# A change to a kernel

A Trainium2 kernel in Tile. Each change is traced through the code before it is run; then its result is given, and at the end why.

## The inputs

From the reference program:

~~~python
D_MODEL = 2048
BATCH = 1
SEQ = 512
DEPTH = 1
DEC_BATCH = 8
DEC_SEQ = 4
PAST_LEN = 2048
PAGE_SIZE = 128
HEAD_DIM = 64
D_CONV = D_MODEL // 2
N_HEADS = (D_MODEL // 2) // HEAD_DIM
D_ATTN = N_HEADS * HEAD_DIM
D_MIX = D_CONV + D_ATTN
CONV_A_WIDTH = 31
DIL_PATTERNS = ((128, 1), (512, 4), (2048, 16))
WIN_MAX = max(w for w, _ in DIL_PATTERNS)
ROPE_THETA = 10000.0
D_FF = 5632
FFN_CONV_WIDTH = 3
EPS = 1e-6
NEG_INF = -1e30
kernel_name = 'hymba_conformer_dilated_convffn_step'
_drawn_inputs = setup_inputs
def setup_inputs(seed: int = 0) -> dict:
    key = jax.random.key(seed)
    ks = jax.random.split(key, 26)
    def nrm(k, shape, s):
        return jax.random.normal(k, shape, jnp.float32) * s
    wb = min(WIN_MAX, PAST_LEN)
    L = DEPTH
    return {
        'x_prompt': nrm(ks[0], (BATCH, SEQ, D_MODEL), 1.0),
        'x_sample': nrm(ks[1], (DEC_BATCH, DEC_SEQ, D_MODEL), 1.0),
        'cache_win_k': nrm(ks[2], (L, DEC_BATCH, wb, N_HEADS, HEAD_DIM), 1.0),
        'cache_win_v': nrm(ks[3], (L, DEC_BATCH, wb, N_HEADS, HEAD_DIM), 1.0),
        'state_conv_a': nrm(ks[4], (L, DEC_BATCH, CONV_A_WIDTH - 1, D_CONV), 0.5),
        'state_ffn_conv': nrm(ks[5], (L, DEC_BATCH, FFN_CONV_WIDTH - 1, 2 * D_FF), 0.5),
        'c_prompt': nrm(ks[6], (BATCH, D_MODEL), 1.0),
        'c_sample': nrm(ks[7], (DEC_BATCH, D_MODEL), 1.0),
        'norm_mix_g': 1.0 + nrm(ks[8], (L, D_MODEL), 0.02),
        'norm_ffn_g': 1.0 + nrm(ks[9], (L, D_MODEL), 0.02),
        'w_ada': nrm(ks[10], (L, D_MODEL, 6 * D_MODEL), 0.5 * D_MODEL ** -0.5),
        'b_ada': nrm(ks[11], (L, 6 * D_MODEL), 0.02),
        'w_in': nrm(ks[12], (L, D_MODEL, 2 * D_CONV + 3 * D_ATTN), D_MODEL ** -0.5),
        'conv_a_w': nrm(ks[13], (L, CONV_A_WIDTH, D_CONV), CONV_A_WIDTH ** -0.5),
        'conv_a_b': nrm(ks[14], (L, D_CONV), 0.02),
        'ln_a_g': 1.0 + nrm(ks[15], (L, D_CONV), 0.02),
        'ln_a_b': nrm(ks[16], (L, D_CONV), 0.02),
        'q_norm_g': 1.0 + nrm(ks[17], (L, HEAD_DIM), 0.02),
        'k_norm_g': 1.0 + nrm(ks[18], (L, HEAD_DIM), 0.02),
        'w_out': nrm(ks[19], (L, D_MIX, D_MODEL), D_MIX ** -0.5),
        'w_up': nrm(ks[20], (L, D_MODEL, 2 * D_FF), D_MODEL ** -0.5),
        'ffn_conv_w': nrm(ks[21], (L, FFN_CONV_WIDTH, 2 * D_FF), FFN_CONV_WIDTH ** -0.5),
        'ffn_conv_b': nrm(ks[22], (L, 2 * D_FF), 0.02),
        'w_down': nrm(ks[23], (L, D_FF, D_MODEL), D_FF ** -0.5),
    }
def setup_inputs(seed=0):
    import zlib
    import numpy as np
    out = dict(_drawn_inputs(seed))
    spreads = {}
    factors = {'norm_mix_g': 2.77,
     'norm_ffn_g': 2.921,
     'conv_a_b': 8.0,
     'ln_a_g': 8.0,
     'ln_a_b': 8.0,
     'q_norm_g': 8.0,
     'k_norm_g': 2.839,
     'ffn_conv_b': 8.0}
    for name, (base, spread) in spreads.items():
        noise = np.random.default_rng([zlib.crc32(name.encode()), seed]).standard_normal(out[name].shape)
        drawn = base * np.exp(spread * noise) if base else spread * noise
        out[name] = __import__('jax').numpy.asarray(drawn.astype(out[name].dtype))
    for name, factor in factors.items():
        out[name] = (out[name] * factor).astype(out[name].dtype)
    return out
~~~

## The kernel

This version passes the check below. Parts that the changes do not touch are left out, as marked.

~~~python
from collections import deque
from contextlib import ExitStack
from functools import partial
from itertools import chain
import numpy as np
import concourse.bass as bass
import concourse.tile as tile
from concourse import mybir
F32 = mybir.dt.float32
F32R = mybir.dt.float32r
AF = mybir.ActivationFunctionType
ALU = mybir.AluOpType
AX = mybir.AxisListType
PSUM = bass.MemoryType.PSUM
P = 128
D = 2048
KT = D // P
SEQ = 512
DB = 8
DT = 4
HALF = 272
HP = 256
HS = 16
N_HEADS = 16
HD = 64
NP = N_HEADS // 2
DC = 1024
CT = DC // P
W_CONV = 31
D_FF = 5632
FT = D_FF // P
UT = 2 * FT
PAST = 2048
EPS = 1e-6
NEG = -1e30
PATTERNS = ((128, 1), (512, 4), (2048, 16))
NOLD = 896
NKEY = NOLD + DB * DT
USEG = 2 + SEQ
UW = USEG + DB * (2 + DT)
UN = UW - 2
CHUNK = 4
NCHUNK = FT // CHUNK
RAW_W = 3
RAW_S = 4
W_BUFS = 5
T_BUFS = 4
QKR = 4
XB = 1
RATE = 2.4
FRATE = 4
TAPS = 3
SIDE2 = 4
PLAN = "h1 a2 h2 a3 h3 a4 h4 a5 h5 a6 a7 h6 m s q7 n v7"
RAW_G = 4
Q = 8
YM = 3
PLAIN = 3
NFIRST = 8
FIRST = ((0, 1), (1, 1), (2, 2), (4, 2), (6, 2), (8, 2), (10, 2), (12, 2), (14, 2))
ADA_STAGES = ([(k, 16 + k, n) for k, n in FIRST] + [(32, 36, 4), (40, 44, 4)] +
              [(48 + k, 64 + k, 4) for k in (0, 4, 8, 12)] + [(80, 84, 4), (88, 92, 4)])
VISITS = ([(f % CHUNK, f + 1 - min(f + 1, CHUNK), min(f + 1, CHUNK), 0 if f == CHUNK else None)
# ... lines 64 to 67 left out
OFF_IDENT, OFF_ONES, OFF_BLK = 0, 128, 256
OFF_HMASK = 384
C_SMALL = 392
C_ROPE = 2 * 2 * HALF
C_PM = 4 * P
C_SM = NKEY
def sample_positions():
    pos = np.arange(PAST)
    keep = (pos >= PAST - 512) | (pos % 16 < DT)
    return pos[keep]
def log_mult(delta):
    m = np.zeros(delta.shape, np.int64)
    for window, dil in PATTERNS:
        m += (delta >= 0) & (delta <= window) & (delta % dil == 0)
    return np.where(m > 0, 8.0 * np.log(np.maximum(m, 1)), NEG).astype(np.float32)
def token_positions():
    s = np.tile(PAST + np.arange(DT), DB // 2)
    return np.concatenate([np.arange(256), s, np.arange(256, 512), s])
def constants():
# ... lines 87 to 96 left out
    rope = np.concatenate([np.tile(cos, (4, 1)), np.tile(np.concatenate([-sin, sin]), (2, 1))], axis=1)
# ... lines 98 to 106 left out
def build(ctx, tc, A):
    nc = tc.nc
    def pool(name, bufs=1, space=None, side=None, to=ctx):
        kw = {"name": name, "bufs": bufs}
        if space is not None:
            kw["space"] = space
        if side is not None:
            kw["side"] = side
        return to.enter_context(tc.tile_pool(**kw))
# ... lines 116 to 123 left out
    def f32(p, shape, name, **kw):
        return p.tile(shape, F32, name=name, **kw)
    def main_ps():
        return ps_main.tile([P, 2, 512], F32, name="acc")
    def halves(t):
        return t[:, :, 0:HALF]
    def pv(t):
        return t[:, :, 0:HP]
    def sv(t):
        return t[:, :, HP:HALF]
    def sv4(t):
        return t[:, :, HP:HALF].rearrange("p c (b t) -> p c b t", t=DT)
    def strided(view, dims):
        return bass.AP(view.tensor, view.offset, [list(view.ap[0])] + dims)
    def per_batch(ap):
        return ap.rearrange("p (c b o) -> p c b o", c=2, o=1).broadcast_to([P, 2, DB // 2, DT])
# ... lines 140 to 162 left out
    def raw_tile():
        return rs.tile([P, 1024], F32, name="raw_s", bufs=RAW_S)
    def load_w(src):
        raw = wp.tile([P, 1024], F32, name="raw_w", bufs=RAW_W)
        ins = nc.sync.dma_start(raw, src).ins
        return raw.rearrange("p (u a m) -> p u a m", u=2, m=P), ins
    def split_w(r3):
        hi = wp.tile([P, 4, P], F32R, name="whi", bufs=3)
        lo = wp.tile([P, 4, P], F32R, name="wlo", bufs=3)
        pace[0] = split(hi, lo, r3)
        return hi, lo
    def at(x, k):
        return [t[:, k] for t in x]
    def mm3(out, whi, wlo, xhi, xlo, start, stop):
        prods = ((whi, xhi), (whi, xlo), (wlo, xhi))
        for i, (w, x) in enumerate(prods):
            for c in range(2):
                nc.tensor.matmul(out[:, c, 0:HALF], lhsT=w, rhs=x[c],
                                 start=start and i == 0, stop=stop and i == 2)
    def mm_unit(out, src, xhi, xlo, k0, start, stop):
        raw, ins = load_w(src)
        for u in range(2):
            hi, lo = split_w(raw[:, u])
            tick(TAPS)
            for a in range(4):
                k = 4 * u + a
                mm3(out, hi[:, a, :], lo[:, a, :], at(xhi, k0 + k), at(xlo, k0 + k),
                    start and k == 0, stop and k == 7)
        return ins
    def mm_pair_unit(outs, src, xhi, xlo, k0, start, stop):
        raw, _ = load_w(src)
        for u in range(2):
            hi, lo = split_w(raw[:, u])
            for a in range(4):
                k = 2 * u + a // 2
                mm3(outs[a % 2], hi[:, a, :], lo[:, a, :], at(xhi, k0 + k), at(xlo, k0 + k),
                    start and k == 0, stop and k == 3)
    def run(*gens):
        for g in gens:
            for _ in g:
                pass
# ... lines 204 to 208 left out
    def tick(n):
        credit[0] = min(credit[0] + n, len(background))
        while credit[0] >= 1:
            credit[0] -= 1
            with tc.issue_after(pace[0]):
                background.popleft()()
    def interleave(main, side, rate):
        due = 0.0
        for n, _ in enumerate(main):
            if n % 2:
                next(pend[0], None)
            due += rate
            while due >= 1.0:
                due -= 1.0
                next(side, None)
    def ada_loads(s, get):
        n = ADA_STAGES[s][2]
        for i in range(KT * n // 4):
            t = get()
            nc.sync.dma_start(t, A[f"w_ada{s}"][i])
            yield t
    def behind(ins, rest):
        with tc.issue_after(ins):
            rest()
    def ada_stage(psp, tmp, s, loaded=None, banks=None):
# ... lines 234 to 236 left out
        ps = banks[0] if banks is not None else psp.tile([P, 512], F32, name="x", bufs=XB)
        loaded = loaded or ada_loads(s, raw_tile)
        def unit(i, t, first, last):
            for k in range(per):
                kt = per * i + k
                for j in range(groups):
                    c = w * (groups * k + j)
                    ins = nc.tensor.matmul(ps[32 * j:32 * j + 9, 0:w], lhsT=silc[:, kt, :], rhs=t[:, c:c + w],
                                           start=first and k == 0, stop=last and k == per - 1).ins
            return ins
# ... lines 247 to 257 left out
        st = tmp.tile([P, 256], F32, name="ast", bufs=1)
# ... lines 259 to 262 left out
        pt = banks[1] if banks is not None else psp.tile([P, 512], F32, name="m")
# ... lines 264 to 267 left out
        for u, t0 in enumerate((t_a, t_b)):
            nc.vector.tensor_tensor(
# ... lines 270 to 272 left out
                op=ALU.add)
    def scale_fold(base, gains, k0, n):
        m = modT[:, base + k0:base + k0 + n, :]
        nc.vector.scalar_tensor_tensor(
            m, m, 1.0, gains[:, k0:k0 + n].rearrange("p (k o) -> p k o", o=1).broadcast_to([P, n, 9]),
            op0=ALU.add, op1=ALU.mult)
    def wtile(tmp):
        return tmp.tile([P, 2, HALF], F32, name="w", bufs=W_BUFS)
    def newton(dst, r, v, tmp, add, mul):
        a = wtile(tmp)
        nc.vector.scalar_tensor_tensor(a, v, add, r, op0=ALU.add, op1=ALU.mult)
        nc.vector.scalar_tensor_tensor(a, a, mul, r, op0=ALU.mult, op1=ALU.mult)
        nc.vector.scalar_tensor_tensor(dst, a, 1.5, r, op0=ALU.add, op1=ALU.mult)
    def rstd_from(ps, n, tmp, dst):
        r = wtile(tmp)
        nc.scalar.activation(r, halves(ps), AF.Ln, bias=eps_t[:, 0:1], scale=1.0 / n)
        nc.scalar.activation(r, r, AF.Exp, scale=-0.5)
        newton(dst, r, halves(ps), tmp, n * EPS, -0.5 / n)
    def sumsq(acc, src, tmp, first):
        if first:
            nc.scalar.activation(acc, src, AF.Square)
        else:
            sq = wtile(tmp)
            nc.scalar.activation(sq, src, AF.Square)
            nc.vector.tensor_tensor(acc, acc, sq, op=ALU.add)
    def ones_sum(ps, w, src, start=True, stop=True):
        for c in range(2):
            nc.tensor.matmul(ps[:, c, 0:HALF], lhsT=w, rhs=src[:, c, :], start=start, stop=stop)
    def modulated(xk, rstd, sc, sh, hi, lo, xn):
        nc.vector.tensor_tensor(xn, xk, rstd, op=ALU.mult)
        nc.scalar.activation(pv(xn), pv(xn), AF.Identity, bias=modT[:, sh, 0:1], scale=modT[:, sc, 0:1])
        nc.vector.tensor_tensor(sv4(xn), sv4(xn), per_batch(modT[:, sc, 1:9]), op=ALU.mult)
        nc.vector.tensor_tensor(sv4(xn), sv4(xn), per_batch(modT[:, sh, 1:9]), op=ALU.add)
        if hi is None:
            return
        for c in range(2):
            split(hi[c], lo[c], xn[:, c])
    def gated_add(dst, ps, gate, tmp):
        nc.vector.scalar_tensor_tensor(pv(dst), pv(ps), modT[:, gate, 0:1], pv(dst),
                                       op0=ALU.mult, op1=ALU.add)
        t = tmp.tile([P, 2, HS], F32, name="tg", bufs=2)
        nc.vector.tensor_tensor(t.rearrange("p c (b t) -> p c b t", t=DT), sv4(ps),
                                per_batch(modT[:, gate, 1:9]), op=ALU.mult)
        nc.vector.tensor_tensor(sv(dst), sv(dst), t, op=ALU.add)
    pinned = [False]
    def pin(ins):
        return tc.keep_in_program_order(ins) if pinned[0] else ins
    def split(hi, lo, src):
        pin(nc.scalar.copy(hi, src))
        return pin(nc.vector.tensor_tensor(lo, src, hi.bitcast(F32), op=ALU.subtract)).ins
    def hl_tiles():
        return tuple(zip(*(hl_half(c) for c in range(2))))
    def hl_half(c):
        return [hlp.tile([P, KT, HALF], F32R, name=f"h{n}{c}") for n in ("hi", "lo")]
    def half_tile():
        return halfp.tile([P, 8, 2, HALF], F32, name="half")
# ... lines 329 to 344 left out
    def qkr_tile():
        return wk.tile([P, 2, HALF], F32, name="qkr", bufs=QKR)
# ... lines 347 to 358 left out
        ins = nc.scalar.activation(sq, xh[k // 8][:, k % 8], AF.Square).ins
# ... lines 360 to 362 left out
    with tc.issue_after(ins):
        nc.scalar.dma_start(rope, A["c_rope"])
        nc.scalar.dma_start(pm, A["c_pm"])
    def first_tile(t, blocks, k0, n):
        ps = main_ps()
        for a, (hi, lo) in enumerate(blocks):
            mm3(ps, hi, lo, xhi_k(k0 + a), xlo_k(k0 + a), a == 0, a == n - 1)
        if k0 == 0:
            nc.scalar.copy(part[:, t], halves(ps))
        else:
            nc.vector.tensor_tensor(part[:, t], halves(ps), part[:, t], op=ALU.add)
    def xhi_k(k):
        return at(hhi, k)
    def xlo_k(k):
        return at(hlo, k)
    def first_tiles(s, k0, n):
        for g in range(n):
            raw, _ = load_w(A[f"w_in0_{s}"][g])
            for u in range(2):
                hi, lo = split_w(raw[:, u])
                for j in range(4 // n):
                    first_tile((8 // n) * g + (4 // n) * u + j,
                               [(hi[:, n * j + a, :], lo[:, n * j + a, :]) for a in range(n)], k0, n)
                yield
    for s, (k0, n) in enumerate(FIRST):
# ... lines 388 to 397 left out
    def qk_tile(src, n, dst_new, hp):
# ... lines 399 to 406 left out
        for c in range(2):
            s_ps = psm.tile([P, 512], F32, name="m")
# ... lines 409 to 423 left out
    def attn_prompt(hp, qr, kr, vt):
        rows = [slice(HD * par, HD * par + HD) for par in range(2)]
        for qi in range(4):
            n = P * (qi + 1)
            shared = qi < 2
            def m_tile():
                return psm.tile([P, 512], F32, name="m")
            def t_tile():
                return wk.tile([P, 512], F32, name="t2k", bufs=T_BUFS)
# ... lines 433 to 444 left out
            for par, s_ps in enumerate(sps):
                p = both[:, 256 * par:256 * par + 256] if shared else t_tile()
                st = wk.tile([P, 3], F32, name="st", bufs=8)
# ... lines 448 to 479 left out
    def project(t):
        if t < 4:
            return part[:, t]
        ps = main_ps()
        mm_unit(ps, w_in[t, 0], hhi, hlo, 0, True, False)
        yield
        mm_unit(ps, w_in[t, 1], hhi, hlo, 8, False, True)
        src = wtile(wk)
        nc.scalar.copy(src, halves(ps))
        yield
        return src
    early = {}
    def q_part(hp):
        src = yield from project(3 * hp)
        early[hp] = qk_tile(src, 0, qs, hp)
    def qk_pair(hp):
        if hp not in early:
            yield from q_part(hp)
        qr = early.pop(hp)
        src = yield from project(3 * hp + 1)
        kr = qk_tile(src, 1, kn, hp)
        nc.scalar.dma_start(A["o_k_p"][hp], pv(kr))
        early[hp] = qr, kr
        heads_qk.add(hp)
    def v_part(hp):
# ... lines 505 to 508 left out
        vt = wk.tile([P, 4, P], F32, name="vt", bufs=1)
        t_ps = psm.tile([P, 512], F32, name="m")
# ... lines 511 to 517 left out
    def qkv(hp):
        return chain(qk_pair(hp), v_part(hp))
    def finish_attention():
        yield from pend[0]
    def ada_rest(stages, psp, tmp):
        for s in stages:
            yield from ada_stage(psp, tmp, s)
    def gate_tile(ps_g):
        sig = wtile(wk)
        sig_ins = nc.scalar.activation(sig, halves(ps_g), AF.Sigmoid).ins
        with tc.issue_after(sig_ins):
            nc.scalar.preload_act_table_set("natural_log_exp_and_others")
        return sig
    def conv_tile(i, ps_v, sig, g_p=None, g_s=None):
        if g_p is None:
            g_p = r2p.tile([P, 30 + SEQ], F32, name="g_p", bufs=2)
            g_s = r2p.tile([P, DB, 30 + DT], F32, name="g_s", bufs=2)
# ... lines 535 to 541 left out
        def win(j):
            return g_p[:, j:j + SEQ].rearrange("p (c n) -> p c n", c=2)
        def tap(j):
            nc.vector.scalar_tensor_tensor(pa, win(j), cw[:, i, j:j + 1], pa, op0=ALU.mult, op1=ALU.add)
        def sample(c):
            pr = wk.tile([P, 4, DT, W_CONV + 1], F32, name="t2k", bufs=T_BUFS)
            win_s = strided(g_s[:, 4 * c:4 * c + 4, :], [[30 + DT, 4], [1, DT], [1, W_CONV]])
            taps = cw[:, i, 0:W_CONV].rearrange("p (a o j) -> p a o j", a=1, o=1).broadcast_to([P, 4, DT, W_CONV])
            nc.vector.tensor_tensor(pr[:, :, :, 0:W_CONV], win_s, taps, op=ALU.mult)
            nc.vector.tensor_reduce(sv4(acc)[:, c], pr[:, :, :, 0:W_CONV], axis=AX.X, op=ALU.add)
            if c:
                nc.vector.tensor_scalar(sv(acc), sv(acc), cw[:, i, W_CONV:W_CONV + 1], None, op0=ALU.add)
                nc.scalar.dma_start(A["o_ca_s"][i], g_s)
# ... lines 555 to 558 left out
        if i:
            background.append(lambda: nc.gpsimd.tensor_tensor(asum, acc, asum if i > 1 else mixA[:, 0], op=ALU.add))
    def conv_group(i):
        sig = None
        for t in (1, 0):
            ps = main_ps()
            for h in range(2):
                mm_unit(ps, w_in[24 + 2 * i + t, h], hhi, hlo, 8 * h, h == 0, h == 1)
                if h and t:
                    sig = gate_tile(ps)
                elif h:
                    conv_tile(i, ps, sig)
                yield
    hk = NOLD // 2
    def attn_sample(j):
        while not {2 * j, 2 * j + 1} <= heads_qk:
            yield
        qb = r2p.tile([P, DB, 2, 32], F32, name="qb")
# ... lines 577 to 584 left out
        p = r2p.tile([P, NKEY], F32, name="p")
        st = wk.tile([P, 6], F32, name="sst", bufs=2)
        for h in range(2):
            w = hk + 32 * h
            s_ps = psm.tile([P, 512], F32, name="x", bufs=XB)
            for o in range(2):
                for n in range(2):
# ... lines 592 to 596 left out
                    for g in range(4):
                        nc.tensor.matmul(s_ps[32 * g:32 * g + 32, 0:hk], lhsT=qb[:, 2 * g + o, n, :],
                                         rhs=ks[g], start=o == 0 and n == 0, stop=o == 1 and n == 1,
                                         skip_group_check=True)
                    if h:
                        for g in range(4):
                            nc.tensor.matmul(s_ps[32 * g:32 * g + 32, hk:w], lhsT=qb[:, 2 * g + o, n, :],
                                             rhs=kn[:, 2 * j + n].rearrange("p c n -> p (c n)"),
                                             start=False, stop=o == 1 and n == 1, skip_group_check=True)
                yield
            nc.vector.tensor_tensor_reduce(p[:, h * hk:h * hk + w], s_ps[:, 0:w], smk[:, h * hk:h * hk + w], scale=1.0,
# ... lines 608 to 614 left out
        o_ps = psm.tile([P, 512], F32, name="x", bufs=XB)
        for kt in range(8):
            w = P if kt < 7 else 32
            if kt == 4:
                while not {2 * j, 2 * j + 1} <= heads:
                    yield
                vnew = r2p.tile([DB * DT, 1, 256], F32, name="vnew")
                t_ps = psm.tile([P, 512], F32, name="m")
                for n in range(2):
                    nc.tensor.transpose(t_ps[0:32, P * n:P * n + P], vn[:, 2 * j + n].rearrange("p c n -> p (c n)"), ident)
                nc.scalar.copy(vnew[:, 0], t_ps[0:32, 0:256])
            if kt % 4 == 0:
                t_ps = psm.tile([P, 512], F32, name="m")
                for q in range(4):
                    wq = P if kt + q < 7 else 32
                    nc.tensor.transpose(t_ps[0:wq, P * q:P * q + P], p[:, P * (kt + q):P * (kt + q) + wq], ident)
                pT = wk.tile([P, 512], F32, name="t2k", bufs=T_BUFS)
                if kt == 0:
# ... lines 633 to 644 left out
            for g in range(4):
                c0 = P * (kt % 4) + 32 * g
                nc.tensor.matmul(o_ps[32 * g:32 * g + 32, :], lhsT=pT[0:w, c0:c0 + 32], rhs=rhs[g],
                                 start=kt == 0, stop=kt == 7)
            yield
        om = wk.tile([P, 8, HD], F32, name="t2k", bufs=T_BUFS)
        nc.vector.tensor_tensor(om, o_ps.rearrange("p (h d) -> p h d", d=HD),
                                hmask.rearrange("p (h o) -> p h o", o=1).broadcast_to([P, 8, HD]), op=ALU.mult)
        od = wk.tile([P, HD], F32, name="t2k", bufs=T_BUFS)
        nc.vector.tensor_reduce(od, om.rearrange("p h d -> p d h"), axis=AX.X, op=ALU.add)
        t_ps = psm.tile([P, 512], F32, name="m")
        nc.tensor.transpose(t_ps[0:HD, 0:P], od, ident)
        src = t_ps[0:HD, 0:P].rearrange("p (c b n r t) -> p c b n r t", c=2, n=2, r=2, t=DT)
        for n in range(2):
# ... lines 659 to 674 left out
    def stages(a, b):
        return ada_rest(range(len(FIRST) + a, len(FIRST) + b), psm, wk)
# ... lines 677 to 679 left out
    def ln_mean():
        tick(len(background))
        ps = main_ps()
        ones_sum(ps, ones, asum)
        ln["mean"] = wtile(wk)
        nc.scalar.activation(ln["mean"], halves(ps), AF.Copy, scale=-1.0 / DC)
        yield
    def ln_var():
        ps = main_ps()
        for i in range(CT):
            nc.vector.tensor_tensor(mixA[:, i], mixA[:, i], ln["mean"], op=ALU.add)
            sq = wtile(wk)
            nc.scalar.activation(sq, mixA[:, i], AF.Square)
            ones_sum(ps, ones, sq, start=i == 0, stop=i == CT - 1)
        ln["rstd"] = wtile(wk)
        rstd_from(ps, DC, wk, ln["rstd"])
        yield
    def ln_apply():
        for i in range(CT):
            nc.vector.tensor_tensor(mixA[:, i], mixA[:, i], ln["rstd"], op=ALU.mult)
            ins = nc.scalar.activation(mixA[:, i], mixA[:, i], AF.Silu, bias=cw[:, i, W_CONV + 2:W_CONV + 3],
                                       scale=cw[:, i, W_CONV + 1:W_CONV + 2]).ins
        with tc.issue_after(ins):
            nc.scalar.preload_act_table_set("natural_log_exp_and_others")
        yield
# ... lines 705 to 707 left out
    mhi, mlo = hl_tiles()
    def split_mixed(k0, src):
        for i in range(0, 8, 2):
            for c in range(2):
                split(mhi[c][:, k0 + i:k0 + i + 2], mlo[c][:, k0 + i:k0 + i + 2], src[:, i:i + 2, c])
    split_mixed(0, mixA)
    x2 = [half_tile()]
    nc.scalar.dma_start(x2[0], A["xT"][:, 0:8])
    def gated(m, ps, tmp):
        gated_add(x2[m // 8][:, m % 8], ps, G1 + m, tmp)
    def first_pair(h, tmp):
        pss = [main_ps(), main_ps()]
        for q in range(2):
            mm_pair_unit(pss, A["w_out0"][2 * h + q], mhi, mlo, 8 * h + 4 * q, q == 0, q == 1)
            yield
        for j in range(2):
            gated(j, pss[j], tmp)
    def conv_half():
        yield from first_pair(0, wk)
        for m in range(2, 8):
            ps = main_ps()
            mm_unit(ps, A["w_out"][m, 0], mhi, mlo, 0, True, True)
            gated(m, ps, wk)
            yield
    side = chain(finish_attention(), side)
    interleave(conv_half(), side, SIDE2)
    run(side)
    scale_fold(SC2, g_ffn, 0, KT)
    nc.scalar.dma_start(A["o_k_n"], kn)
    nc.scalar.dma_start(A["o_v_n"], vn)
# ... lines 738 to 745 left out
    psf = pool("psf", bufs=4, space=PSUM)
    x2.append(half_tile())
    nc.scalar.dma_start(x2[1], A["xT"][:, 8:16])
    ssum2 = op.tile([P, 2, HALF], F32, name="ssum", bufs=1)
    def finished(m):
        nc.scalar.dma_start(A["o_y"][m], x2[m // 8][:, m % 8])
    def rest():
        yield from first_pair(1, op)
        for m in range(2):
            finished(m)
            sumsq(ssum2, x2[0][:, m], op, m == 0)
        for m in range(2, KT - 2):
            ps = main_ps()
            for h in range(1 if m < 8 else 0, 2):
                yield mm_unit(ps, A["w_out"][m, h], mhi, mlo, 8 * h, h == 0 or m < 8, h == 1)
            gated(m, ps, op)
            finished(m)
            sumsq(ssum2, x2[m // 8][:, m % 8], op, False)
    last_ada = len(FIRST) + 7
    raw_g = deque()
    loads = ada_loads(last_ada, lambda: og.tile([P, 1024], F32, name="raw_g", bufs=RAW_G))
    def loaded():
        while True:
            yield raw_g.popleft()
    ada = ada_stage(psf, op, last_ada, loaded(), [psf.tile([P, 512], F32, name="b") for _ in range(2)])
    for i, ins in enumerate(rest()):
        if ins is not None and i >= 2:
            if i >= 5 and i % 2:
                for _ in range(2):
                    next(ada, None)
            with tc.issue_after(ins):
                t = next(loads, None)
            if t is not None:
                raw_g.append(t)
    run(ada)
    def kept(src):
        hi = og.tile([P, 4, P], F32R, name="ghi", bufs=8)
        lo = og.tile([P, 4, P], F32R, name="glo", bufs=8)
        split(hi, lo, src)
        return hi, lo
    def mm_half(out, hi, lo, xhi, xlo, c, k0, start, stop):
        for a in range(4):
            for q, (w, x) in enumerate(((hi, xhi), (hi, xlo), (lo, xhi))):
                ins = nc.tensor.matmul(out[:, 0:HALF], lhsT=w[:, a], rhs=x[c][:, k0 + a],
                                       start=start and a == 0 and q == 0, stop=stop and a == 3 and q == 2,
                                       skip_group_check=True).ins
        return ins
    def gated_half(m, c, ps):
        dst = x2[m // 8][:, m % 8, c]
        nc.vector.scalar_tensor_tensor(dst[:, 0:HP], ps[:, 0:HP], modT[:, G1 + m, 0:1], dst[:, 0:HP],
                                       op0=ALU.mult, op1=ALU.add)
        t = op.tile([P, HS], F32, name="th", bufs=2)
        gate = modT[:, G1 + m, 1 + 4 * c:5 + 4 * c].rearrange("p (b o) -> p b o", o=1).broadcast_to([P, DB // 2, DT])
        nc.vector.tensor_tensor(t.rearrange("p (b t) -> p b t", t=DT),
                                ps[:, HP:HALF].rearrange("p (b t) -> p b t", t=DT), gate, op=ALU.mult)
        nc.vector.tensor_tensor(dst[:, HP:HALF], dst[:, HP:HALF], t, op=ALU.add)
    rstd2 = op.tile([P, 2, HALF], F32, name="rstd", bufs=1)
    def squared(m, c, first):
        sq = wtile(op)[:, c]
        nc.scalar.activation(sq, x2[m // 8][:, m % 8, c], AF.Square)
        if first:
            nc.vector.tensor_tensor(ssum2[:, c], ssum2[:, c], sq, op=ALU.add)
        return sq
    def norm_half(c, sq, ins):
        ps = bank()[:, 0:HALF]
        with tc.issue_after(ins):
            nc.tensor.matmul(ps, lhsT=ones, rhs=ssum2[:, c], start=True, stop=False)
            nc.tensor.matmul(ps, lhsT=ones, rhs=sq, start=False, stop=True)
        r, a = wtile(op)[:, c], wtile(op)[:, c]
        nc.scalar.activation(r, ps, AF.Ln, bias=eps_t[:, 0:1], scale=1.0 / D)
        nc.scalar.activation(r, r, AF.Exp, scale=-0.5)
        nc.vector.scalar_tensor_tensor(a, ps, D * EPS, r, op0=ALU.add, op1=ALU.mult)
        nc.vector.scalar_tensor_tensor(a, a, -0.5 / D, r, op0=ALU.mult, op1=ALU.mult)
        nc.vector.scalar_tensor_tensor(rstd2[:, c], a, 1.5, r, op0=ALU.add, op1=ALU.mult)
    def bank():
        return psf.tile([P, 512], F32, name="b")
    def normalized(c, h, j, n):
        x = x2[h][:, j:j + n, c]
        r = rstd2[:, c].rearrange("p (o n) -> p o n", o=1).broadcast_to([P, n, HALF])
        pin(nc.vector.tensor_tensor(x, x, r, op=ALU.mult))
        k = 8 * h + j
        xs = x[:, :, HP:HALF].rearrange("p k (b t) -> p k b t", t=DT)
        for base, alu in ((SC2, ALU.mult), (SH2, ALU.add)):
            m = modT[:, base + k:base + k + n, 1 + 4 * c:5 + 4 * c].rearrange("p k (b o) -> p k b o", o=1)
            pin(nc.vector.tensor_tensor(xs, xs, m.broadcast_to([P, n, DB // 2, DT]), op=alu))
    def shifted(c, h, j, n):
        for i in range(j, j + n):
            k = 8 * h + i
            x = x2[h][:, i, c, 0:HP]
            pin(nc.scalar.activation(x, x, AF.Identity, bias=modT[:, SH2 + k, 0:1], scale=modT[:, SC2 + k, 0:1]))
    def blocks(c, h, j, n):
        k = 8 * h + j
        split(bhi[c][:, k:k + n], blo[c][:, k:k + n], x2[h][:, j:j + n, c])
    def combine(j, n):
        b11, b12, b21, b22 = (x2[h][:, j:j + n, c] for h in range(2) for c in range(2))
        pin(nc.vector.tensor_tensor(b11, b12, b11, op=ALU.subtract))
        yield
        split(T1[0][:, j:j + n], T1[1][:, j:j + n], b11)
        yield
        pin(nc.vector.tensor_tensor(b12, b22, b12, op=ALU.subtract))
        yield
        split(T3[0][:, j:j + n], T3[1][:, j:j + n], b12)
        yield
        pin(nc.vector.tensor_tensor(b22, b22, b11, op=ALU.subtract))
        yield
        split(T2[0][:, j:j + n], T2[1][:, j:j + n], b22)
        yield
        pin(nc.vector.tensor_tensor(b21, b21, b22, op=ALU.subtract))
        yield
    copies = [(n, b, i) for n in "kv" for b in range(DB) for i in range(8)]
    def shift_cache(ins, n=1):
        for _ in range(n):
            if copies:
                name, b, i = copies.pop(0)
                with tc.issue_after(ins):
                    nc.sync.dma_start(
                        A[f"o_{name}_s"][b, i * D2D:(i + 1) * D2D].rearrange("(p f) -> p f", p=P),
                        A[f"cache_{name}"][b, DT * DC + i * D2D:DT * DC + (i + 1) * D2D].rearrange("(p f) -> p f", p=P))
    def mm1(out, whi, wlo, xhi, xlo, start, stop):
        for i, (w, x) in enumerate(((whi, xhi), (whi, xlo), (wlo, xhi))):
            nc.tensor.matmul(out[:, 0:HALF], lhsT=w, rhs=x, start=start and i == 0, stop=stop and i == 2,
                             skip_group_check=True)
    def direct(f, outs, load, step):
        for h in range(2):
            raws = [load(A["w_up"][t, h]) for t in (f, FT + f)]
            shift_cache(raws[1][1])
            for u in range(2):
                for i, (raw, _) in enumerate(raws):
                    hi, lo = split_w(raw[:, u])
                    step(h, u, i)
                    for a in range(4):
                        k = 4 * u + a
                        b1, b2 = at(bhi, 8 * h + k), at(blo, 8 * h + k)
                        for q, (w, x) in enumerate(((hi, b1), (hi, b2), (lo, b1))):
                            for c in range(2):
                                nc.tensor.matmul(outs[i][c][:, 0:HALF], lhsT=w[:, a], rhs=x[c],
                                                 start=h == 0 and k == 0 and q == 0, stop=h == 1 and k == 7 and q == 2,
                                                 skip_group_check=True)
    def halves_of(ts):
        return [[t[:, c] for c in range(2)] for t in ts]
    todo = [(c, h, j, 4) for c in range(2) for h in range(2) for j in (0, 4)]
    prep = deque()
    for n, chunk in enumerate(todo):
        prep.append((normalized, chunk))
        prep.append((shifted, chunk))
        if n:
            prep.append((blocks, todo[n - 1]))
    prep.append((blocks, todo[-1]))
    def prepare(n):
        for _ in range(min(n, len(prep))):
            step, chunk = prep.popleft()
            step(*chunk)
    def first_weights(n):
        h, u, i = n // 4, n // 2 % 2, n % 2
        if not u:
            raws[i] = load_w(A["w_up"][i * FT, h])
            if i:
                shift_cache(raws[i][1])
        return kept(raws[i][0][:, u])
    bhi, blo = [None, None], [None, None]
    keep, first, raws = [], [], [None, None]
    accs = [main_ps(), main_ps()]
    for c in range(2):
        for i, m in enumerate((KT - 2, KT - 1)):
            for h in range(2):
                raw = None
                if c == 0:
                    raw, _ = load_w(A["w_out"][m, h])
                for u in range(2):
                    n = 4 * i + 2 * h + u
                    if c == 0:
                        keep.append(kept(raw[:, u]))
                    hi, lo = keep[n]
                    ins = mm_half(accs[c][:, i], hi, lo, mhi, mlo, c, 8 * h + 4 * u, h == 0 and u == 0, h == 1 and u == 1)
                    if c and n == 1:
                        norm_half(0, sq, ins)
                        bhi[0], blo[0] = hl_half(0)
                    if c:
                        first.append(first_weights(n))
            gated_half(m, c, accs[c][:, i])
            sq = squared(m, c, i == 0)
            if c:
                finished(m)
    accs = [main_ps(), main_ps()]
    outs = [[[accs[c][:, i] for c in range(2)] for i in range(2)]]
    pinned[0] = True
    prepare(4)
    for c in range(2):
        for h in range(2):
            for u in range(2):
                for i in range(2):
                    n = 4 * h + 2 * u + i
                    hi, lo = first[n]
                    if i == 0:
                        prepare(3)
                    ins = mm_half(accs[c][:, i], hi, lo, bhi, blo, c, 8 * h + 4 * u, h == 0 and u == 0, h == 1 and u == 1)
                    if c == 0 and n == 0:
                        norm_half(1, sq, ins)
                        bhi[1], blo[1] = hl_half(1)
    hs.close()
    o2.close()
    o1.close()
    fs = ctx.enter_context(ExitStack())
    hf = pool("hf", to=fs)
    def operand(name):
        return [hf.tile([P, Q, HALF], F32R, name=name + n) for n in ("hi", "lo")]
    T1, T2, T3 = operand("t1"), operand("t2"), operand("t3")
    B11, B21, B22, T4 = ([t[c][:, k:k + 8] for t in (bhi, blo)] for c, k in ((0, 0), (0, 8), (1, 8), (1, 0)))
    fe = pool("fe", to=fs)
    fw = f32(fe, [P, UT, 4], "fw")
    nc.scalar.dma_start(fw, A["ffn_conv"])
    nraw = [0]
    def load_u(src):
        nraw[0] += 1
        if nraw[0] % 5 in (2, 4):
            raw = fe.tile([P, 1024], F32, name="raw_x", bufs=2)
            ins = nc.sync.dma_start(raw, src).ins
            return raw.rearrange("p (u a m) -> p u a m", u=2, m=P), ins
        return load_w(src)
    us = [f32(fe, [P, UW], n, bufs=1) for n in ("usg", "usv")]
    fp = None
    for t in us:
        nc.gpsimd.memset(t[:, 0:2], 0.0)
    def segments(t):
        return t[:, USEG:].rearrange("p (b w) -> p b w", w=2 + DT)
    def open_us(st_in, j):
        for i, t in enumerate(us):
            nc.scalar.copy(segments(t)[:, :, 0:2], st_in[:, 2 * j + i])
    def place(us, c, op, ps, t=None):
        prompt = us[:, 2 + HP * c:2 + HP * (c + 1)]
        sample = us[:, USEG:].rearrange("p (c b w) -> p c b w", c=2, w=2 + DT)[:, c, :, 2:]
        op(prompt, ps[:, 0:HP], t and t[:, 0:HP])
        op(sample, ps[:, HP:HALF].rearrange("p (b t) -> p b t", t=DT),
           t and t[:, HP:HALF].rearrange("p (b t) -> p b t", t=DT))
    def plus(out, ps, t):
        nc.vector.tensor_tensor(out, ps, t, op=ALU.add)
    def copied(out, ps, t):
        nc.scalar.copy(out, ps)
    def state_tile(c):
        st_in = fe.tile([P, 2 * CHUNK, DB, 2], F32, name="st_in", bufs=2)
        nc.scalar.dma_start(st_in, A["state_f"][c])
        return st_in
    def placed(outs, st_in, j):
        open_us(st_in, j)
        for t, out in zip(us, outs):
            for c in range(2):
                place(t, c, copied, out[c])
    def product(out, w, b, start, stop):
        for u in range(2):
            hi, lo = split_w(w[:, u])
            for a in range(4):
                k = 4 * u + a
                mm1(out, hi[:, a], lo[:, a], b[0][:, k], b[1][:, k], start and k == 0, stop and k == 7)
    def part_tile(name, bufs=1):
        return fe.tile([P, HALF], F32, name=name, bufs=bufs)
    def up_weights(f):
        g0, _ = load_u(A["w_up"][f, 0])
        v0, _ = load_u(A["w_up"][FT + f, 0])
        v1, ins = load_u(A["w_up"][FT + f, 1])
        shift_cache(ins)
        s1 = fe.tile([P, 1024], F32, name="sum", bufs=1).rearrange("p (u a m) -> p u a m", u=2, m=P)
        nc.vector.tensor_tensor(s1, v0, v1, op=ALU.add)
        nc.vector.tensor_tensor(v0, g0, v0, op=ALU.subtract)
        return g0, v0, v1, s1
    def up_mm(f, b1, b2, b3):
        a11, s3, a22, s1 = weights.pop(f)
        usg, usv = us
        a12, ins = load_u(A["w_up"][f, 1])
        shift_cache(ins)
        product(b1, a11, B11, True, True)
        p1 = part_tile("p1")
        nc.scalar.copy(p1, b1[:, 0:HALF])
        nc.vector.tensor_tensor(a11, s1, a11, op=ALU.subtract)
        product(b2, a12, B21, True, True)
        nc.vector.tensor_tensor(a12, a12, a11, op=ALU.subtract)
        place(usg, 0, plus, b2, p1)
        product(b1, a11, T2, False, True)
        u2 = part_tile("u2")
        nc.scalar.copy(u2, b1[:, 0:HALF])
        product(b3, s1, T1, True, True)
        p5 = fp.tile([P, HALF], F32, name="p5", bufs=1)
        nc.scalar.copy(p5, b3[:, 0:HALF])
        product(b1, s3, T3, False, True)
        u3 = part_tile("u3")
        nc.scalar.copy(u3, b1[:, 0:HALF])
        place(usv, 1, plus, p5, u3)
        product(b3, a12, B22, False, True)
        place(usg, 1, plus, b3, u2)
        product(b1, a22, T4, False, True)
        place(usv, 0, copied, b1)
    def up_conv(m, us, tails, slot):
        nc.gpsimd.tensor_copy(tails[:, slot, 0, :], us[:, SEQ:SEQ + 2])
        nc.gpsimd.tensor_copy(tails[:, slot, 1:9, :], segments(us)[:, :, DT:DT + 2])
        acc = fp.tile([P, UN], F32, name="ca", bufs=2)
        nc.scalar.activation(acc, us[:, 0:UN], AF.Identity, bias=fw[:, m, 3:4], scale=fw[:, m, 0:1])
        for j in (1, 2):
            nc.vector.scalar_tensor_tensor(acc, us[:, j:j + UN], fw[:, m, j:j + 1], acc, op0=ALU.mult, op1=ALU.add)
        return acc
    acts = {}
    def gated_act(f):
# ... lines 1046 to 1049 left out
        a = fp.tile([P, 2, HALF], F32, name="a", bufs=1)
        nc.vector.tensor_tensor(pv(a), gt[:, 0:SEQ].rearrange("p (c n) -> p c n", c=2),
                                vl[:, 0:SEQ].rearrange("p (c n) -> p c n", c=2), op=ALU.mult)
        def smp(t):
            return strided(t[:, USEG:UN], [[24, 2], [6, 4], [1, DT]])
        nc.vector.tensor_tensor(sv4(a), smp(gt), smp(vl), op=ALU.mult)
        hi = fp.tile([P, 2, HALF], F32R, name="ahi", bufs=5)
        lo = fp.tile([P, 2, HALF], F32R, name="alo", bufs=5)
# ... lines 1058 to 1060 left out
    def down(v, between=lambda: None):
        g, k0, n, extra = VISITS[v]
        if extra is not None:
            raw, _ = load_u(A["w_downx"][int(extra > 0)])
            xhi, xlo = split_w(raw[:, 0])
        for q in range(2):
            raw, ins = load_u(A["w_down"][v, q])
            if q:
                shift_cache(ins)
            pss = []
            for j in range(2):
                hi, lo = split_w(raw[:, j])
                pss.append(main_ps())
                for k in range(n):
                    ahi, alo = acts[k0 + k]
                    mm3(pss[j], hi[:, k, :], lo[:, k, :], ahi, alo, k == 0, k == n - 1 and extra is None)
                if extra is None:
                    summed(4 * g + 2 * q + j, pss[j])
            for j in range(2 if extra is not None else 0):
                ahi, alo = acts[extra]
                mm3(pss[j], xhi[:, 2 * q + j, :], xlo[:, 2 * q + j, :], ahi, alo, False, True)
                summed(4 * g + 2 * q + j, pss[j])
            if not q:
                between()
    def summed(m, ps):
        nym[0] += 1
        if spare and nym[0] % 2:
            ym = spare[nym[0] // 2 % len(spare)]
        else:
            ym = fp.tile([P, 2, HALF], F32, name="ym", bufs=YM)
        nc.scalar.activation(pv(ym), pv(ps), AF.Copy, scale=modT[:, G2 + m, 0:1])
        nc.vector.tensor_tensor(sv4(ym), sv4(ps), per_batch(modT[:, G2 + m, 1:9]), op=ALU.mult)
        nc.gpsimd.dma_start(A["o_y"][m], ym, accum_op=ALU.add)
    st_in = state_tile(0)
    tails, weights = [None], {}
    def tails_tile():
        tails[0] = fe.tile([P, 2 * CHUNK, 9, 2], F32, name="tails", bufs=2)
# ... lines 1098 to 1100 left out
    def while_sums(h, u, i):
        next(sums, None)
    outs.append([[bank(), bank()] for _ in range(2)])
    direct(1, outs[1], load_u, while_sums)
    def last_sums(h, u, i):
# ... lines 1106 to 1110 left out
        elif u == 0:
            j = 4 * i
            split(T4[0][:, j:j + 4], T4[1][:, j:j + 4], x2[1][:, j:j + 4, 0])
            if i:
                hx.close()
                fp = pool("fp", to=fs, side="right")
                pinned[0] = False
        elif i == 0:
            gated_act(0)
        else:
            weights[PLAIN] = up_weights(PLAIN)
    outs.append(halves_of([main_ps(), main_ps()]))
    direct(2, outs[2], load_u, last_sums)
    for f in range(1, PLAIN):
        placed(outs[f], st_in, f)
        gated_act(f)
    for f in range(PLAIN, FT):
# ... lines 1128 to 1135 left out
        def ahead():
            if f + 1 < FT:
                weights[f + 1] = up_weights(f + 1)
        for v in {3: (0,), 4: (1, 2)}.get(f, (f - 2,))[:-1]:
            down(v)
        if f < FT - 1:
            down({3: 0}.get(f, f - 2), ahead)
    spare.extend(t[:, 0:2 * HALF].rearrange("p (c n) -> p c n", c=2) for t in us)
    spare.append(fe.tile([P, 1024], F32, name="sum", bufs=1)[:, 0:2 * HALF].rearrange("p (c n) -> p c n", c=2))
# ... lines 1145 to 1147 left out
def tok(xp, xs):
    s = xs.reshape(DB * DT, -1)
    return np.concatenate([xp[0:256], s[0:16], xp[256:512], s[16:32]], axis=0)
def untok(y):
    p = np.concatenate([y[0:256], y[272:528]], axis=0)
    s = np.concatenate([y[256:272], y[528:544]], axis=0)
    return p, s
def chan(a, n):
    return np.asarray(a).reshape(n, P).T
def kernel(**inputs):
    import concourse.bacc as _bacc
    from concourse.bass_utils import run_bass_kernel_spmd as _run
    I = {k: np.asarray(v) for k, v in inputs.items()}
    small, rope, pm, sm = constants()
    def units(w, tiles):
        a = w.reshape(2, 8, P, -1, P)
        a = a.transpose(3, 0, 2, 1, 4)
        return np.ascontiguousarray(a[tiles].reshape(len(tiles), 2, P, 8 * P))
    xT = np.ascontiguousarray(tok(I["x_prompt"][0], I["x_sample"]).T.reshape(KT, P, 2, HALF).transpose(1, 0, 2, 3))
    c9 = np.concatenate([I["c_prompt"], I["c_sample"]], axis=0)
    cT = np.ascontiguousarray(c9.T.reshape(KT, P, 9).transpose(1, 0, 2))
    params = np.concatenate([chan(I["b_ada"][0], 96), chan(I["norm_mix_g"][0], KT), chan(I["norm_ffn_g"][0], KT),
                             np.zeros((P, 2), np.float32)], axis=1)
    conv_a = np.concatenate([I["conv_a_w"][0], I["conv_a_b"], I["ln_a_g"], I["ln_a_b"]], axis=0)
# ... lines 1172 to 1174 left out
    qk_g = np.stack([np.tile(np.roll(g, s), 2) for s in (0, HD // 2) for g in (I["q_norm_g"][0], I["k_norm_g"][0])],
                    axis=1)
    def pair_units(w, pairs):
        a = w.reshape(4, 4, P, -1, P)[:, :, :, pairs]
        return np.ascontiguousarray(a.transpose(3, 0, 2, 1, 4, 5).reshape(len(pairs), 4, P, 8 * P))
    a_tiles = [t for i in range(CT) for t in (i, CT + i)]
    qkv_tiles = [16 + 8 * n + hp for hp in range(NP) for n in range(3)]
    w_in = units(I["w_in"][0], np.array(qkv_tiles + a_tiles))
    w4 = I["w_in"][0].reshape(KT, P, -1, P)[:, :, np.array(qkv_tiles[:4] + [CT, 0, CT + 1, 1])].transpose(1, 2, 0, 3)
    w_in0 = {f"w_in0_{i}": w4[:, :, k:k + n].reshape(P, n, 1024).transpose(1, 0, 2) for i, (k, n) in enumerate(FIRST)}
    w_out0 = pair_units(I["w_out"][0], np.array([[0, 1]]))[0]
    wa = I["w_ada"][0].reshape(KT, P, 96, P)
    w_ada = {}
    for i, (t_a, t_b, n) in enumerate(ADA_STAGES):
        per = 4 // n
        a = np.concatenate([wa[:, :, t:t + n] for t in (t_a, t_b)], axis=2).reshape(KT // per, per, P, 2 * n * P)
        w_ada[f"w_ada{i}"] = a.transpose(0, 2, 1, 3).reshape(KT // per, P, 1024)
    w_out = units(I["w_out"][0], np.arange(16))
# ... lines 1193 to 1196 left out
    for v, (g, k0, n, extra) in enumerate(VISITS):
# ... lines 1198 to 1230 left out
    aps = {k: nc.dram_tensor(k, a.shape, mybir.dt.from_np(a.dtype), kind="ExternalInput").ap()
           for k, a in arrays.items()}
    for k, s in outs.items():
        aps[k] = nc.dram_tensor(k, s, F32, kind="ExternalOutput").ap()
# ... lines 1235 to 1237 left out
    R = {k: np.asarray(r[k]) for k in outs}
    yp, ys = untok(R["o_y"].reshape(D, 2 * HALF).T)
    def heads(a):
        return np.ascontiguousarray(a.reshape(DC, SEQ).T.reshape(1, 1, SEQ, N_HEADS, HD))
    def new_rows(a):
        return a.reshape(2, HD, NP, DB, DT).transpose(3, 4, 2, 0, 1).reshape(DB, DT, N_HEADS, HD)
    def window(old, new):
        return np.concatenate([old.reshape(DB, PAST - DT, N_HEADS, HD), new_rows(new)], axis=1)[None]
# ... lines 1246 to 1256 left out
~~~

## The check

Each version is built for the chip and then run in the instruction-level simulator with its race detector on. The run must end, and the outputs must be finite and agree with the reference within bounds. A version can fail by a data race, a semaphore race, a deadlock, NaN or inf, wrong values, a read of memory that it has not written, or a refusal by the build. The simulator fills memory that was never written with NaN and refuses most reads of bytes that still belong to an earlier tile. Tile gives a tile its slot at its first write; tiles of one tag take their slots in the order in which the code first writes them, while other ready work may be reordered; a deadlock over slots is found when the kernel is built.

## Change 1, to the kernel above

~~~diff
--- before.py
+++ after.py
@@ -891,6 +891,8 @@
         if n:
             prep.append((blocks, todo[n - 1]))
     prep.append((blocks, todo[-1]))
+    prep[3], prep[4] = prep[4], prep[3]
+    prep[2], prep[3], prep[4] = prep[2], prep[4], prep[3]
     def prepare(n):
         for _ in range(min(n, len(prep))):
             step, chunk = prep.popleft()
@@ -922,6 +924,9 @@
                         bhi[0], blo[0] = hl_half(0)
                     if c:
                         first.append(first_weights(n))
+                        pinned[0] = True
+                        prepare({2: 2, 4: 2, 5: 1, 6: 2}.get(n, 0))
+                        pinned[0] = False
             gated_half(m, c, accs[c][:, i])
             sq = squared(m, c, i == 0)
             if c:
@@ -929,14 +934,13 @@
     accs = [main_ps(), main_ps()]
     outs = [[[accs[c][:, i] for c in range(2)] for i in range(2)]]
     pinned[0] = True
-    prepare(4)
     for c in range(2):
         for h in range(2):
             for u in range(2):
                 for i in range(2):
                     n = 4 * h + 2 * u + i
                     hi, lo = first[n]
-                    if i == 0:
+                    if i == 0 and n:
                         prepare(3)
                     ins = mm_half(accs[c][:, i], hi, lo, bhi, blo, c, 8 * h + 4 * u, h == 0 and u == 0, h == 1 and u == 1)
                     if c == 0 and n == 0:
~~~

### Trace

1. The diff, in order.
 - Hunk 1 permutes entries 2, 3 and 4 of `prep`.
 - Hunk 2 adds, in the `c == 1` pass of the w_out tail, `prepare({2: 2, 4: 2, 5: 1, 6: 2}.get(n, 0))` between `pinned[0] = True` and `False`. It touches `x2`, `bhi[0]`, `blo[0]`, `rstd2` and `modT`.
 - Hunk 3 removes `prepare(4)` before the next loop.
 - Hunk 3 also changes `if i == 0:` to `if i == 0 and n:` before `prepare(3)`. It governs when the `bhi` and `blo` blocks are written for both values of `c`.

2. `prep` is built from 8 chunks. Write N, S and B for normalized, shifted and blocks. The indices are 0 N0, 1 S0, 2 N1, 3 S1, 4 B0, 5 N2, 6 S2, 7 B1, 8 N3, 9 S3, 10 B2, 11 N4, 12 S4, 13 B3, 14 N5, 15 S5, 16 B4, 17 N6, 18 S6, 19 B5, 20 N7, 21 S7, 22 B6, 23 B7. That is 24 entries.

3. Does hunk 1 reorder them? The first line gives 3 = B0 and 4 = S1. The second line puts entry 4 (S1) at 3 and entry 3 (B0) at 4. The net order is the original one, so B0 follows S0 and N0 as it must.

4. Are the early steps ready where they are now called? In the tail, `n = 4 * i + 2 * h + u`.
 - `norm_half(0, sq, ins)` and `bhi[0], blo[0] = hl_half(0)` run at `c and n == 1`, ahead of the first `prepare(2)` at n = 2 (N0, S0).
 - n = 4 pops N1 and S1, n = 5 pops B0, and n = 6 pops N2 and S2. Seven entries are popped, as many as the former 4 + 3.

5. Do these steps overwrite residual data too early? N0, N1 and N2 touch k = 0..3, 4..7 and 8..11 for c = 0. The remaining `gated_half` and `finished(m)` calls concern m = 14 and 15, in N3's chunk (k = 12..15). N3 is index 8 and is not popped here. The earlier `finished` reads of k 0..11 were traced before these writes, and Tile orders write after read.

6. Does B0 wait for a slot that cannot be freed? It writes `bhi[0]`, whose predecessor under that name in `hlp` is `mhi[0]`. The last reads of `mhi[0]` are the c = 0 `mm_half` calls, all traced earlier. For this slot the pinned ScalarE and VectorE work therefore waits only on older work. `ps` banks and operand shapes are unchanged.

7. Next is the `bhi` loop with c = 0, where `n = 4 * h + 2 * u + i`. A read at (h, u) needs the block for `k0 = 8h + 4u`.
 - n = 0: no call, 7 popped. B0 (needs 5) is written.
 - n = 2: 10 popped, B1 needs 8.
 - n = 4: 13 popped, B2 needs 11.
 - n = 6: 16 popped, B3 needs 14.
 All c = 0 reads are covered. `bhi[1], blo[1] = hl_half(1)` occurs at c = 0, n = 0, ahead of every c = 1 step.

8. Then c = 1. `n` does not include `c`, so it is 0 again on the first trip and `if i == 0 and n:` skips the call. The count stays at 16, meaning indices 0..15 are done and the last is S5. `mm_half(accs[1][:, 0], hi, lo, bhi, blo, 1, 0, ...)` reads `x[c][:, k0 + a]`, that is `bhi[1][:, 0:4]` and `blo[1][:, 0:4]`. The writer is B4, index 16, which needs 17 pops. Before the change the count here was 7 + 4·3 = 19, so B4 had been traced.

9. Could anything else have filled those bytes under that name? `bhi[1]` is a fresh tile from `hl_half(1)`. Its only writer in the printed lines before this point is `blocks(1, ...)`, and B4 is the first such call. At n = 0 and n = 1 the tile has no write at all, hence not even a slot. Its predecessor `mhi[1]` is another tile. This read's dependency for its data can only point to an earlier traced write, so no wait makes this read see B4's data.

10. The remaining c = 1 trips:
 - n = 2: 19 popped, while B5 needs 20, so k = 4..7 are missing.
 - n = 4: 22 popped, while B6 needs 23, so k = 8..11 are missing.
 - n = 6: the last two are popped, 24 in all, so B7 is present.
 Three of the four block groups are thus read before they are written.

11. Weighing: the net-identity swap, the early calls and the c = 0 pass all hold. The skipped call at c = 1, n = 0 is decided by plain Python counts and holds on every schedule. The first failure forecast is the TensorE read of `bhi[1]` and `blo[1]` before any write, ahead of any NaN or wrong sum it would produce.

Verdict before the run: it reads memory that it has not written, or goes out of bounds (chance of passing: 2 in 100).

### Result

The version read memory that it had not written, or went out of bounds.

~~~text
RuntimeError: Attempt to read data for sbuf tensor hhi1_11883 (id: 1361) accessed memory that's potentially conflicting with
  - hhi1_9420 (line 326, 
~~~

## Trying a fix

Steps 8 to 10 found this: `hhi1_11883` is the unwritten `bhi[1]`, and `hhi1_9420`, made by the same line 326, is its predecessor `mhi[1]`. The message is cut there. The repair must restore only the call at `c == 1`, `n == 0`.

~~~diff
--- before.py
+++ after.py
@@ -941,5 +941,5 @@
                     n = 4 * h + 2 * u + i
                     hi, lo = first[n]
-                    if i == 0 and n:
+                    if i == 0 and (c or n):
                         prepare(3)
                     ins = mm_half(accs[c][:, i], hi, lo, bhi, blo, c, 8 * h + 4 * u, h == 0 and u == 0, h == 1 and u == 1)
~~~

The c = 0 trips still end at 16 pops. The c = 1 trips then reach 19, 22, 24 and 24, against the 17, 20, 23 and 24 that B4 to B7 need, so each block is traced before its read. No tile is added. What remains is a fault hidden so far: the seven early steps are pinned beside unpinned weight splits, though they wait only on older work. Chance of passing: 88 in 100.

The patched version passed the check.

The run confirms that restoring the call at `c == 1`, `n == 0` lets the check pass; the patched version was not run on a chip. The patch cures the fault and keeps the early steps, giving up only the skip in the second pass. Naming `hhi1_9420` as `mhi[1]` is likely rather than shown, since `hhi` and `hlo` are set in left-out lines. No run tested the other hunks alone.

## Why change 1 failed

In straight code like this kernel's, Tile makes a read depend only on a write traced before it. Here that order comes from plain pops off `prep`, counted in Python. Before the change the plain `if i == 0:` called `prepare(3)` on the first trip of both passes, which put B4 ahead of its reader. A chip would meet the fault too: by the code, the product would be formed before its operand is written. That was not run there.

The trace in hindsight. The forecast was right. Step 8 decided it, by noticing that `n` omits `c`, and step 9 explained why no earlier write had given the tile its slot. The counts of steps 8 and 10 hold on a recount. Step 6 leaned on the creation of `hlp`, which is not printed; the message points to shared bytes only for `hhi1`, one of the four names. The pass of the patched version, which keeps the early calls, agrees with steps 4 to 6 without testing them alone.

To carry over. When a guard meant to skip only the first trip tests an index that restarts in an outer loop, run the guard again at each later pass of the outer loop. Recount there the queued writes popped before each read.
